# Rebased tile numbering for the second expert pass and a one-count offset on the X-accumulation semaphores

A Trainium2 kernel in raw Bass, reviewed for correctness before it was run.

## The reference

~~~python
import jax, jax.numpy as jnp
from jax import lax
import numpy as np
D_MODEL = 1024
BATCH = 1
SEQ = 256
DEPTH = 2
BRANCH_W = 512
N_BRANCH = 3
CONV_K = 3
POOL_WINDOWS = (2, 4, 8, 16)
N_POOL_GROUPS = 4
POOL_GROUP_W = BRANCH_W // N_POOL_GROUPS
N_HEADS = 8
N_KV_HEADS = 2
HEAD_DIM = 64
KV_W = N_KV_HEADS * HEAD_DIM
WINDOW = 128
BLOCK = 128
ROPE_THETA = 10000.0
NEG_INF = -1e30
D_FF = 3584
N_EXPERTS = 8
TOP_K = 2
D_FF_EXPERT = 1792
PLE_DIM = 256
EPS = 1e-6
OFF_CONV_C = BRANCH_W
OFF_CONV_U = 2 * BRANCH_W
OFF_POOL = 3 * BRANCH_W
OFF_Q = OFF_POOL + BRANCH_W
OFF_K = OFF_Q + N_HEADS * HEAD_DIM
OFF_V = OFF_K + KV_W
OFF_GATE = OFF_V + KV_W
D_IN = OFF_GATE + N_BRANCH * D_MODEL
kernel_name = 'hybrid_conv_pool_swa_moe_trunk'
def rms_norm(x, g):
    xf = x.astype(jnp.float32)
    y = xf * lax.rsqrt(jnp.mean(xf * xf, axis=-1, keepdims=True) + EPS)
    return (y * g.astype(jnp.float32)).astype(x.dtype)
def rotary(x, positions):
    half = HEAD_DIM // 2
    inv_freq = ROPE_THETA ** (-2.0 * jnp.arange(half, dtype=jnp.float32) / HEAD_DIM)
    ang = positions.astype(jnp.float32)[..., None] * inv_freq
    cos = jnp.cos(ang)[:, :, None, :]
    sin = jnp.sin(ang)[:, :, None, :]
    xf = x.astype(jnp.float32)
    x1, x2 = xf[..., :half], xf[..., half:]
    return jnp.concatenate([x1 * cos - x2 * sin, x2 * cos + x1 * sin], axis=-1).astype(x.dtype)
def short_conv_mixer(b_gate, c_gate, u, conv_w):
    v = c_gate * u
    y = lax.conv_general_dilated(
        v, conv_w.astype(v.dtype)[:, None, :], window_strides=(1,),
        padding=((CONV_K - 1, 0),), dimension_numbers=('NWC', 'WIO', 'NWC'),
        feature_group_count=BRANCH_W)
    return b_gate * y
def pool_mixer(u, pool_w, pool_scale):
    B, S, _ = u.shape
    uf = u.astype(jnp.float32).reshape(B, S, N_POOL_GROUPS, POOL_GROUP_W)
    cs = jnp.cumsum(uf, axis=1)
    cs0 = jnp.pad(cs, ((0, 0), (1, 0), (0, 0), (0, 0)))
    t1 = jnp.arange(1, S + 1)
    lo = jnp.maximum(t1[:, None] - jnp.array(POOL_WINDOWS, dtype=jnp.int32)[None, :], 0)
    g_idx = jnp.arange(N_POOL_GROUPS)[None, :]
    cs_lo = cs0[:, lo, g_idx, :]
    count = (t1[:, None] - lo).astype(jnp.float32)[None, :, :, None]
    pooled = (cs - cs_lo) / count - uf
    mixed = jnp.einsum('bsgc,gcd->bsgd', pooled.astype(u.dtype), pool_w)
    return mixed.reshape(B, S, BRANCH_W) * pool_scale
def sliding_window_attention(q, k, v, sinks):
    B, S = q.shape[0], q.shape[1]
    nb = S // BLOCK
    G = N_HEADS // N_KV_HEADS
    qb = q.reshape(B, nb, BLOCK, N_KV_HEADS, G, HEAD_DIM)
    def band(t):
        prev = jnp.pad(t, ((0, 0), (BLOCK, 0), (0, 0), (0, 0)))[:, :S]
        return jnp.concatenate(
            [prev.reshape(B, nb, BLOCK, N_KV_HEADS, HEAD_DIM),
             t.reshape(B, nb, BLOCK, N_KV_HEADS, HEAD_DIM)], axis=2)
    kb, vb = band(k), band(v)
    scores = jnp.einsum('bnqkgd,bnjkd->bnkgqj', qb, kb,
                        preferred_element_type=jnp.float32) * (HEAD_DIM ** -0.5)
    qi = jnp.arange(BLOCK)[:, None] + BLOCK
    kj = jnp.arange(2 * BLOCK)[None, :]
    dist = qi - kj
    blk = jnp.arange(nb)[:, None, None]
    valid = (dist >= 0) & (dist < WINDOW) & (blk * BLOCK - BLOCK + kj >= 0)
    scores = jnp.where(valid[None, :, None, None], scores, NEG_INF)
    sink = sinks.astype(jnp.float32).reshape(1, 1, N_KV_HEADS, G, 1, 1)
    m = jnp.maximum(jnp.max(scores, axis=-1, keepdims=True), sink)
    pexp = jnp.exp(scores - m)
    denom = jnp.sum(pexp, axis=-1, keepdims=True) + jnp.exp(sink - m)
    probs = (pexp / denom).astype(v.dtype)
    out = jnp.einsum('bnkgqj,bnjkd->bnqkgd', probs, vb)
    return out.reshape(B, S, N_HEADS * HEAD_DIM)
def token_mixing(h, positions, w_in, conv_w, pool_w, pool_scale, sinks, w_branch, w_out):
    B, S, _ = h.shape
    proj = h @ w_in
    a_b, a_c, a_u, pool_u, q, k, v, gate_logits = jnp.split(
        proj, [OFF_CONV_C, OFF_CONV_U, OFF_POOL, OFF_Q, OFF_K, OFF_V, OFF_GATE], axis=-1)
    y_conv = short_conv_mixer(a_b, a_c, a_u, conv_w)
    y_pool = pool_mixer(pool_u, pool_w, pool_scale)
    q = rotary(q.reshape(B, S, N_HEADS, HEAD_DIM), positions)
    k = rotary(k.reshape(B, S, N_KV_HEADS, HEAD_DIM), positions)
    v = v.reshape(B, S, N_KV_HEADS, HEAD_DIM)
    y_att = sliding_window_attention(q, k, v, sinks)
    branches = jnp.stack([y_conv, y_pool, y_att], axis=2)
    branches = jnp.einsum('bsrc,rcd->bsrd', branches, w_branch)
    gates = jax.nn.sigmoid(gate_logits.reshape(B, S, N_BRANCH, D_MODEL))
    merged = jnp.sum(gates * branches, axis=2)
    return merged @ w_out
def swiglu(h, w_gu, w_down, d_ff):
    gu = h @ w_gu
    return (jax.nn.silu(gu[..., :d_ff]) * gu[..., d_ff:]) @ w_down
def moe_ffn(h, w_router, w_gu, w_down):
    B, S, D = h.shape
    ht = h.reshape(B * S, D)
    logits = (ht @ w_router).astype(jnp.float32)
    top_vals, top_idx = lax.top_k(logits, TOP_K)
    top_w = jax.nn.softmax(top_vals, axis=-1)
    combine = jnp.sum(jax.nn.one_hot(top_idx, N_EXPERTS, dtype=jnp.float32) * top_w[..., None], axis=1)
    out = jnp.zeros((B * S, D), jnp.float32)
    for e in range(N_EXPERTS):
        y = swiglu(ht, w_gu[e], w_down[e], D_FF_EXPERT)
        out = out + combine[:, e:e + 1] * y.astype(jnp.float32)
    return out.astype(h.dtype).reshape(B, S, D)
def setup_inputs(seed: int = 0) -> dict:
    key = jax.random.key(seed)
    ks = jax.random.split(key, 24)
    def nrm(k, shape, scale):
        return jax.random.normal(k, shape, jnp.float32) * scale
    def gain(k, shape):
        return 1.0 + 0.01 * jax.random.normal(k, shape, jnp.float32)
    n_dense = (DEPTH + 1) // 2
    n_moe = DEPTH // 2
    return {
        'x': nrm(ks[0], (BATCH, SEQ, D_MODEL), 1.0),
        'p': nrm(ks[1], (DEPTH, BATCH, SEQ, PLE_DIM), 1.0),
        'positions': jnp.broadcast_to(jnp.arange(SEQ, dtype=jnp.int32), (BATCH, SEQ)),
        'norm_mix_g': gain(ks[2], (DEPTH, D_MODEL)),
        'w_in': nrm(ks[3], (DEPTH, D_MODEL, D_IN), D_MODEL ** -0.5),
        'conv_w': nrm(ks[4], (DEPTH, CONV_K, BRANCH_W), CONV_K ** -0.5),
        'pool_w': nrm(ks[5], (DEPTH, N_POOL_GROUPS, POOL_GROUP_W, POOL_GROUP_W), POOL_GROUP_W ** -0.5),
        'pool_scale': 1.0 + 0.1 * jax.random.normal(ks[6], (DEPTH, BRANCH_W), jnp.float32),
        'attn_sinks': nrm(ks[7], (DEPTH, N_HEADS), 1.0),
        'w_branch': nrm(ks[8], (DEPTH, N_BRANCH, BRANCH_W, D_MODEL), BRANCH_W ** -0.5),
        'w_out': nrm(ks[9], (DEPTH, D_MODEL, D_MODEL), D_MODEL ** -0.5),
        'norm_ffn_g': gain(ks[10], (DEPTH, D_MODEL)),
        'ffn_w_gu': nrm(ks[11], (n_dense, D_MODEL, 2 * D_FF), D_MODEL ** -0.5),
        'ffn_w_down': nrm(ks[12], (n_dense, D_FF, D_MODEL), D_FF ** -0.5),
        'moe_router': nrm(ks[13], (n_moe, D_MODEL, N_EXPERTS), D_MODEL ** -0.5),
        'moe_w_gu': nrm(ks[14], (n_moe, N_EXPERTS, D_MODEL, 2 * D_FF_EXPERT), D_MODEL ** -0.5),
        'moe_w_down': nrm(ks[15], (n_moe, N_EXPERTS, D_FF_EXPERT, D_MODEL), D_FF_EXPERT ** -0.5),
        'norm_ple_g': gain(ks[16], (DEPTH, D_MODEL)),
        'ple_w_proj': nrm(ks[17], (DEPTH, PLE_DIM, D_MODEL), PLE_DIM ** -0.5),
        'ple_w_gate': nrm(ks[18], (DEPTH, D_MODEL, D_MODEL), D_MODEL ** -0.5),
        'final_norm_g': gain(ks[19], (D_MODEL,)),
    }
def reference(x, p, positions, norm_mix_g, w_in, conv_w, pool_w, pool_scale, attn_sinks,
              w_branch, w_out, norm_ffn_g, ffn_w_gu, ffn_w_down, moe_router, moe_w_gu,
              moe_w_down, norm_ple_g, ple_w_proj, ple_w_gate, final_norm_g):
    for i in range(DEPTH):
        h = rms_norm(x, norm_mix_g[i])
        x = x + token_mixing(h, positions, w_in[i], conv_w[i], pool_w[i], pool_scale[i],
                             attn_sinks[i], w_branch[i], w_out[i])
        h = rms_norm(x, norm_ffn_g[i])
        if i % 2 == 0:
            x = x + swiglu(h, ffn_w_gu[i // 2], ffn_w_down[i // 2], D_FF)
        else:
            x = x + moe_ffn(h, moe_router[i // 2], moe_w_gu[i // 2], moe_w_down[i // 2])
        h = rms_norm(x, norm_ple_g[i])
        x = x + jax.nn.sigmoid(h @ ple_w_gate[i]) * (p[i] @ ple_w_proj[i])
    return rms_norm(x, final_norm_g)
_drawn_inputs = setup_inputs
def setup_inputs(seed=0):
    import zlib
    import numpy as np
    out = dict(_drawn_inputs(seed))
    spreads = {}
    factors = {'norm_mix_g': 2.716,
     'attn_sinks': 19.205,
     'norm_ffn_g': 13.046,
     'norm_ple_g': 200.0,
     'final_norm_g': 182.558,
     'p': 3.937,
     'ple_w_proj': 3.944,
     'ple_w_gate': 5.795}
    for name, (base, spread) in spreads.items():
        noise = np.random.default_rng([zlib.crc32(name.encode()), seed]).standard_normal(out[name].shape)
        drawn = base * np.exp(spread * noise) if base else spread * noise
        out[name] = __import__('jax').numpy.asarray(drawn.astype(out[name].dtype))
    for name, factor in factors.items():
        out[name] = (out[name] * factor).astype(out[name].dtype)
    return out
~~~

## The kernel before

This version passed the check below.

Parts that the change does not touch are left out, as marked.

~~~python
from contextlib import ExitStack
import numpy as np
import concourse.bass as bass
from concourse import mybir
F32 = mybir.dt.float32
F32R = mybir.dt.float32r
I32 = mybir.dt.int32
U32 = mybir.dt.uint32
ALU = mybir.AluOpType
ACT = mybir.ActivationFunctionType
AX = mybir.AxisListType
P = 128
D = 1024
SEQ = 256
NB = SEQ // P
KD = D // P
DEPTH = 2
BW = 512
CH = BW // P
HEADS, KV_HEADS, HD = 8, 2, 64
HALF = HD // 2
D_FF = 3584
EXPERTS = 8
D_FFE = 1792
PLE = 256
EPS = 1e-6
NEG = -1e30
OFF_POOL, OFF_Q, OFF_K, OFF_GATE = 1536, 2048, 2560, 2816
RAW, SPLIT = 7, 3
TILE = 2048
BODY_F = 7
BODY_TILES = 3 * BODY_F
T_CHAN = 3
T_GATE = T_CHAN + 8
T_OUT = T_GATE + 18
T_FFN = T_OUT + 4
FFN_BODIES = [D_FF // (256 * BODY_F), EXPERTS]
T_PLE = [T_FFN + BODY_TILES * n for n in FFN_BODIES]
LAYER_T0 = [0, T_PLE[0] + 5]
N_TILES = LAYER_T0[1] + T_PLE[1] + 5
# ... lines 41 to 64 left out
def trunk(nc, x, p, positions, norm_mix_g, w_in, conv_w, pool_w, pool_scale, attn_sinks, w_branch,
# ... lines 66 to 68 left out
    with ctx:
        def sb(name, shape, dt=F32):
            return ctx.enter_context(nc.sbuf_tensor(name, shape, dt))
        def sem(name):
            return ctx.enter_context(nc.semaphore(name))
        raw = sb("raw", [P, RAW, TILE])
        split = sb("split", [P, SPLIT, 2, TILE], F32R)
        X = sb("X", [P, NB, D])
        Y = sb("Y", [P, NB, D])
        M = sb("M", [P, NB, D])
# ... lines 79 to 130 left out
        G = sb("G", [P, NB, P], F32R)
        GT = sb("GT", [P, SEQ], F32R)
# ... lines 133 to 149 left out
        ps = ctx.enter_context(nc.psum_tensor("ps", [P, 8, 512], F32))
        landed = [sem(f"landed{i}") for i in range(RAW)]
        hi_ready, lo_ready, tile_used = sem("hi_ready"), sem("lo_ready"), sem("tile_used")
        consts = sem("consts")
# ... lines 154 to 181 left out
        aT_lo = [sem(f"aT_lo{i}") for i in range(3)]
        x_ffn = [sem(f"x_ffn{i}") for i in range(3)]
        logit_done, route_step, sel_ready, rank_done = (
            sem("logit_done"), sem("route_step"), sem("sel_ready"), sem("rank_done"))
        routed, yn_hi, yn_lo = sem("routed"), sem("yn_hi"), sem("yn_lo")
        g_ready = [None] + [sem(f"g_ready{i}") for i in (1, 2)]
        route_done = [None] + [sem(f"route_done{i}") for i in (1, 2)]
        gT_ready = [None] + [sem(f"gT_ready{i}") for i in (1, 2)]
        ws_ready = [None] + [sem(f"ws_ready{i}") for i in (1, 2)]
        gathered = [None] + [sem(f"gathered{i}") for i in (1, 2)]
        xe_hi = [None] + [sem(f"xe_hi{i}") for i in (1, 2)]
        xe_lo = [None] + [sem(f"xe_lo{i}") for i in (1, 2)]
        ye_hi = [None] + [sem(f"ye_hi{i}") for i in (1, 2)]
        ye_lo = [None] + [sem(f"ye_lo{i}") for i in (1, 2)]
        scattered = [None] + [sem(f"scattered{i}") for i in (1, 2)]
        landed2 = [sem(f"landed2_{i}") for i in range(RAW)]
        hi_ready2, lo_ready2, tile_used2 = sem("hi_ready2"), sem("lo_ready2"), sem("tile_used2")
        pass2_in = sem("pass2_in")
        stored = sem("stored")
        STREAMS = {1: (landed, hi_ready, lo_ready, tile_used),
                   2: (landed2, hi_ready2, lo_ready2, tile_used2)}
        def slot(t, s, n):
            return split[:, t % SPLIT, s, :].rearrange("p (k n) -> p k n", n=n)
        def raw_slot(t, n):
            return raw[:, t % RAW, :].rearrange("p (k n) -> p k n", n=n)
        def wait_product(eng, b, last, signal, n, t, i=0, per=0, stream=1):
            if b == last:
                eng.wait_ge(STREAMS[stream][3], t + 1 + i * per)
            else:
                eng.wait_ge(signal, n)
        block = ctx.enter_context(nc.Block())
        @block.sync
        def _(sp):
            def fetch(t, parts, i=0, per=0, stream=1):
                land, _, lo, _ = STREAMS[stream]
                if t >= RAW:
                    sp.wait_ge(lo, t - RAW + 1 + i * per)
                for dst, src in parts:
                    sp.dma_start(dst, src).then_inc(land[t % RAW], 32 // len(parts))
            def rows(w, k0, nk, c0, n):
                return w[k0 * P:(k0 + nk) * P, c0:c0 + n].rearrange("(k p) n -> p k n", p=P)
            def ffn(stream, t0, w_gu, w_down, d_ff, f0, i=0):
                j = 0
                for step, kind, f in body_schedule(False):
# ... lines 226 to 228 left out
                    if kind == "d":
                        src = w_down[bass.ds((f0 + f) * 256, 256), :].rearrange("(k p) n -> p k n", p=P)
                        fetch(t, [(raw_slot(t, D), src)], i, BODY_TILES, stream)
                    else:
                        k0 = 0 if kind == "a" else 4
                        parts = []
                        for s in range(2):
                            src = w_gu[k0 * P:(k0 + 4) * P, bass.ds(s * d_ff + (f0 + f) * 256, 256)]
                            parts.append((raw_slot(t, 512)[:, :, s * 256:(s + 1) * 256],
                                          src.rearrange("(k p) n -> p k n", p=P)))
                        fetch(t, parts, i, BODY_TILES, stream)
                    j += 1
            def experts(stream, t0):
                with sp.Fori(0, EXPERTS) as e:
                    gu = moe_w_gu[0, bass.ds(e, 1)].rearrange("e k n -> (e k) n")
                    dn = moe_w_down[0, bass.ds(e, 1)].rearrange("e k n -> (e k) n")
                    ffn(stream, t0, gu, dn, D_FFE, 0, e)
            for l in range(DEPTH):
                t = LAYER_T0[l]
# ... lines 248 to 255 left out
                    for nh in range(2):
                        u = t + T_GATE + 3 * (2 * r + nh)
                        for i in range(2):
                            fetch(u + i, [(raw_slot(u + i, 512),
                                           rows(w, 4 * i, 4, OFF_GATE + r * D + nh * 512, 512))])
                        fetch(u + 2, [(raw_slot(u + 2, 512), rows(w_branch[l, r], 0, CH, nh * 512, 512))])
                for i in range(4):
                    fetch(t + T_OUT + i, [(raw_slot(t + T_OUT + i, D), rows(w_out[l], 2 * i, 2, 0, D))])
                if l == 0:
                    with sp.Fori(0, FFN_BODIES[0]) as i:
                        ffn(1, t + T_FFN, ffn_w_gu[0], ffn_w_down[0], D_FF, i * BODY_F, i)
                else:
                    experts(1, t + T_FFN)
                    sp.wait_ge(routed, 1)
                    more = sp.value_load(more_i[0:1, 0:1], min_val=0, max_val=1)
                    with sp.If(more > 0):
                        sp.wait_ge(lo_ready, t + T_PLE[1])
                        experts(2, 0)
                        sp.wait_ge(lo_ready2, EXPERTS * BODY_TILES)
                u = t + T_PLE[l]
                fetch(u, [(raw_slot(u, D), rows(ple_w_proj[l], 0, 2, 0, D))])
                for i in range(4):
                    fetch(u + 1 + i, [(raw_slot(u + 1 + i, D), rows(ple_w_gate[l], 2 * i, 2, 0, D))])
            for b in range(NB):
                sp.wait_ge(y_ready, 6 * NB + b + 1)
                sp.dma_start(out[0, b * P:(b + 1) * P, :], Y[:, b, :]).then_inc(stored, 16)
            sp.wait_ge(stored, 16 * NB)
        gains = [norm_mix_g[0:1, :], norm_ffn_g[0:1, :], norm_ple_g[0:1, :],
                 norm_mix_g[1:2, :], norm_ffn_g[1:2, :], norm_ple_g[1:2, :],
                 final_norm_g.rearrange("(a n) -> a n", a=1)]
        def on_all(row):
            return row.broadcast_to([P, row.shape[-1]])
        @block.gpsimd
        def _(pool):
            pool.dma_start(X[:, :, :], x[0].rearrange("(b p) n -> p b n", p=P)).then_inc(x_in, 16)
            pool.dma_start(g_row[:, :], on_all(gains[0])).then_inc(g_in, 16)
# ... lines 292 to 356 left out
        def _(act):
            done = [0]
            def chain(ins):
                done[0] += 1
                ins.then_inc(act_step, 1)
                act.wait_ge(act_step, done[0])
            def split_hi(t, i=0, per=0, stream=1):
                land, hi, _, used = STREAMS[stream]
                visits = BODY_TILES // RAW if per else 0
                act.wait_ge(land[t % RAW], 32 * (t // RAW + 1) + i * (32 * visits))
                if t >= SPLIT:
                    act.wait_ge(used, t - SPLIT + 1 + i * per)
                act.activation(split[:, t % SPLIT, 0, :], raw[:, t % RAW, :], ACT.Copy).then_inc(hi, 1)
            def turn_hi(n):
                for half in range(2):
# ... lines 372 to 377 left out
            def softmax_exp(l, u):
# ... lines 379 to 386 left out
                ins.then_inc(exped, 1)
            def body(s, nb, moe, t0, i, last_split):
                stream = 2 if s == 2 else 1
                aT = aT_moe if moe else aT_dense
                j = 0
                for step, kind, f in body_schedule(moe):
                    if step == "tile":
                        if j + 2 < BODY_TILES + last_split:
                            split_hi(t0 + j + 2, i, BODY_TILES, stream)
                        j += 1
                    elif step == "swiglu":
                        for b in range(nb):
                            wait_product(act, b, nb - 1, gu_done, f + 1 + i * BODY_F, t0 + j - 1, i,
                                         BODY_TILES, stream)
                            bank = 4 + (f % 2 if moe else b)
                            act.activation(sg[:, b, 0:256], ps[:, bank, 0:256], ACT.Silu
                                           ).then_inc(silu_ready[s], 1)
                    elif step == "turn":
                        act.wait_ge(a_turned[s], f + 1 + i * BODY_F)
                        act.activation(aT[:, f % 2, 0], ps[:, 6 + f % 2, 0:nb * SEQ].rearrange(
                            "p (k n) -> p k n", k=2), ACT.Copy).then_inc(aT_hi[s], 1)
                    elif step == "route":
# ... lines 409 to 411 left out
                        gather_hi(s, 2 + i * 2)
                    elif step == "close" and moe:
                        act.wait_ge(STREAMS[stream][3], t0 + BODY_TILES + i * BODY_TILES)
                        act.wait_ge(ws_ready[s], 1 + i)
                        for nh in range(2):
                            act.activation(ye[:, 0, nh * 512:(nh + 1) * 512], ps[:, nh, :], ACT.Copy,
                                           scale=w_slot[:, 0:1]).then_inc(ye_hi[s], 1)
            def gather_hi(s, n):
                for half in range(2):
                    act.wait_ge(gathered[s], n + half + 1)
                    act.activation(xe[:, 0, 4 * half:4 * half + 4, :],
                                   ps[:, 2 + half, :].rearrange("p (k n) -> p k n", k=4), ACT.Copy
                                   ).then_inc(xe_hi[s], 1)
            def experts(s, t0):
                gather_hi(s, 0)
                if s == 2:
                    act.wait_ge(tile_used, LAYER_T0[1] + T_PLE[1])
                    for t in range(2):
                        split_hi(t, stream=2)
                with act.Fori(0, EXPERTS - 1) as e:
                    body(s, 1, True, t0, e, 2)
                body(s, 1, True, t0, EXPERTS - 1, 0)
            act.wait_ge(rope_ang, 1)
            act.activation(sin2[:, :, 1, :], ang[:, 0], ACT.Sin).then_inc(rope_ready, 1)
            act.activation(sin2[:, :, 0, :], ang[:, 0], ACT.Sin, scale=-1.0).then_inc(rope_ready, 1)
            act.activation(cos1[:, :, :], ang[:, 1], ACT.Sin).then_inc(rope_ready, 1)
            split_hi(0)
            split_hi(1)
            for l in range(DEPTH):
                t0 = LAYER_T0[l]
                act.wait_ge(p_turned, l + 1)
                act.activation(pT[:, 0], ps[:, 5, :].rearrange("p (k n) -> p k n", k=2), ACT.Copy
                               ).then_inc(pT_hi, 1)
                turn_hi(4 * l)
                for j in range(T_CHAN):
                    split_hi(t0 + j + 2)
                for b in range(NB):
                    wait_product(act, b, NB - 1, kv_done, l + 1, t0 + 2)
                    act.activation(v_sb[:, b, :], ps[:, b, P:2 * P], ACT.Copy).then_inc(v_ready, 1)
                for j in range(8):
                    split_hi(t0 + T_CHAN + j + 2)
                    if j < 2:
                        act.wait_ge(tile_used, t0 + T_CHAN + j + 1)
# ... lines 455 to 472 left out
                for c in range(6):
                    for step in range(3):
                        split_hi(t0 + T_GATE + 3 * c + step + 2)
                        at = 3 * c + step
                        if at == 0:
# ... lines 478 to 499 left out
                turn_hi(4 * l + 1)
                for i in range(4):
                    split_hi(t0 + T_OUT + i + 2)
                turn_hi(4 * l + 2)
                if l == 0:
                    with act.Fori(0, FFN_BODIES[0]) as i:
                        body(0, NB, False, t0 + T_FFN, i, 2)
                else:
                    act.wait_ge(y_ready, NB * 5)
                    act.activation(yn[:, 0], Y[:, :, :], ACT.Copy).then_inc(yn_hi, 1)
                    for b in range(NB):
                        act.wait_ge(sel_ready, b + 1)
                        act.activation(wts[:, b, 1:2], wts[:, b, 0:1], ACT.Exp).then_inc(route_step, 1)
                    experts(1, t0 + T_FFN)
                    act.wait_ge(routed, 1)
                    more = act.value_load(more_i[0:1, 0:1], min_val=0, max_val=1)
                    with act.If(more > 0):
                        experts(2, 0)
                        act.wait_ge(tile_used2, EXPERTS * BODY_TILES)
                u = t0 + T_PLE[l]
                if l:
                    split_hi(u)
                    split_hi(u + 1)
                split_hi(u + 2)
                for b in range(NB):
                    wait_product(act, b, NB - 1, proj_done, l + 1, u)
                    act.activation(M[:, b, :].rearrange("p (h n) -> p h n", h=2), ps[:, 4 * b:4 * b + 2, :],
                                   ACT.Copy).then_inc(proj_out, 1)
                turn_hi(4 * l + 3)
                for i in range(4):
                    if u + 3 + i < N_TILES:
                        split_hi(u + 3 + i)
                for b in range(NB):
                    wait_product(act, b, NB - 1, pg_done, l + 1, u + 4)
                    if b:
                        act.wait_ge(x_ple, NB * l + b)
                    act.activation(sg[:, :, :], ps[:, 2 * b:2 * b + 2, :], ACT.Sigmoid).then_inc(psig, 1)
        @block.vector
        def _(dve):
            done = [0]
            def chain(ins):
                done[0] += 1
                ins.then_inc(dve_step, 1)
                dve.wait_ge(dve_step, done[0])
            def split_lo(t, i=0, per=0, stream=1):
                _, hi, lo, _ = STREAMS[stream]
                dve.wait_ge(hi, t + 1 + i * per)
                dve.tensor_tensor(split[:, t % SPLIT, 1, :], raw[:, t % RAW, :],
                                  split[:, t % SPLIT, 0, :].bitcast(F32), ALU.subtract).then_inc(lo, 1)
            def norm(n):
# ... lines 550 to 621 left out
            def gather_lo(s, n):
                for half in range(2):
                    dve.wait_ge(xe_hi[s], n + half + 1)
                    ks = slice(4 * half, 4 * half + 4)
                    dve.tensor_tensor(xe[:, 1, ks, :], ps[:, 2 + half, :].rearrange("p (k n) -> p k n", k=4),
                                      xe[:, 0, ks, :].bitcast(F32), ALU.subtract).then_inc(xe_lo[s], 1)
            def body(s, nb, moe, t0, i, last_split):
                stream = 2 if s == 2 else 1
                aT = aT_moe if moe else aT_dense
                j = 0
                for step, kind, f in body_schedule(moe):
                    if step == "tile":
                        if j + 2 < BODY_TILES + last_split:
                            split_lo(t0 + j + 2, i, BODY_TILES, stream)
                        j += 1
                    elif step == "swiglu":
                        for b in range(nb):
                            dve.wait_ge(silu_ready[s], nb * f + b + 1 + i * (nb * BODY_F))
                            bank = 4 + (f % 2 if moe else b)
                            dve.tensor_tensor(tmp[:, b * 256:(b + 1) * 256], ps[:, bank, 256:512],
                                              sg[:, b, 0:256], ALU.mult).then_inc(act_ready[s], 1)
                    elif step == "turn":
                        dve.wait_ge(aT_hi[s], f + 1 + i * BODY_F)
                        dve.tensor_tensor(aT[:, f % 2, 1], ps[:, 6 + f % 2, 0:nb * SEQ].rearrange(
                            "p (k n) -> p k n", k=2), aT[:, f % 2, 0].bitcast(F32), ALU.subtract
                            ).then_inc(aT_lo[s], 1)
                    elif step == "scatter":
                        dve.wait_ge(scattered[s], f + 1 + i * NB)
                        add_to_x(f, 2, x_ffn[s])
                    elif step == "route":
                        dve.wait_ge(gT_ready[s], 2 + i)
                        dve.tensor_copy(w_slot[:, :], ps[:, 2, SEQ:SEQ + 1]).then_inc(ws_ready[s], 1)
                        build_g(s, i + 1 + (EXPERTS if s == 2 else 0), g_ready[s])
                    elif step == "gather":
                        gather_lo(s, 2 + i * 2)
                    elif step == "close" and moe:
                        for nh in range(2):
                            dve.wait_ge(ye_hi[s], nh + 1 + i * 2)
                            cols = slice(nh * 512, (nh + 1) * 512)
                            dve.scalar_tensor_tensor(out=ye[:, 1, cols], in0=ps[:, nh, :],
                                                     scalar=w_slot[:, 0:1], in1=ye[:, 0, cols].bitcast(F32),
                                                     op0=ALU.mult, op1=ALU.subtract).then_inc(ye_lo[s], 1)
                    elif step == "close":
                        for b in range(nb):
                            wait_product(dve, b, nb - 1, down_done, 1 + i, t0 + BODY_TILES - 1, i, BODY_TILES)
                            add_to_x(b, 2 * b, x_ffn[s])
            def experts(s, t0):
                dve.memset(ye[:, :, :].bitcast(U32), 0).then_inc(ye_lo[s], 2)
                dve.memset(GT[:, :].bitcast(U32), 0).then_inc(gT_ready[s], 1)
                build_g(s, 0 if s == 1 else EXPERTS, g_ready[s])
                gather_lo(s, 0)
                if s == 2:
                    for t in range(2):
                        split_lo(t, stream=2)
                with dve.Fori(0, EXPERTS - 1) as e:
                    body(s, 1, True, t0, e, 2)
                body(s, 1, True, t0, EXPERTS - 1, 0)
                for b in range(NB):
                    dve.wait_ge(scattered[s], EXPERTS * NB + b + 1)
                    add_to_x(b, 2, x_ffn[s])
            PI = float(np.pi)
            def parts(value, bits, count):
                got = []
                for _ in range(count):
                    e = int(np.floor(np.log2(abs(value))))
                    q = 2.0 ** (e - bits + 1)
                    got.append(float(np.floor(value / q) * q))
                    value -= got[-1]
                return got
            dve.wait_ge(pos_in, 32)
            chain(dve.tensor_copy(pos_f[:, :], pos_i[:, :]))
# ... lines 693 to 710 left out
            for l in range(DEPTH):
                t0 = LAYER_T0[l]
                norm(3 * l)
                if l == 0:
                    split_lo(0)
                    split_lo(1)
                dve.wait_ge(pT_hi, l + 1)
                dve.tensor_tensor(pT[:, 1], ps[:, 5, :].rearrange("p (k n) -> p k n", k=2),
                                  pT[:, 0].bitcast(F32), ALU.subtract).then_inc(pT_lo, 1)
                turn_lo(4 * l)
                for j in range(2):
                    split_lo(t0 + j + 2)
                if l == 0:
                    dve.wait_ge(rope_ready, 3)
                for b in range(NB):
                    wait_product(dve, b, NB - 1, q_done, l + 1, t0 + 1)
                    rotate(ps[:, 4 + b, :], [q_rot[:, b, :].rearrange("p (h d) -> p h d", h=HEADS)], HEADS, b, 4 * l + b)
                split_lo(t0 + 4)
                for b in range(NB):
                    wait_product(dve, b, NB - 1, kv_done, l + 1, t0 + 2)
# ... lines 731 to 734 left out
                for j in range(8):
                    split_lo(t0 + T_CHAN + j + 2)
                    cs = slice(2 * (j % 2), 2 * (j % 2) + 2)
                    if j in (2, 3):
# ... lines 739 to 784 left out
                for c in range(6):
                    for step in range(3):
                        split_lo(t0 + T_GATE + 3 * c + step + 2)
                        at = 3 * c + step
                        if at == 0:
# ... lines 790 to 819 left out
                        if at == 8:
                            for h in range(2):
                                dve.wait_ge(att_hi, 2 * l + h + 1)
                                dve.tensor_tensor(brv[:, 5, 2 * h:2 * h + 2, :],
                                                  ps[:, 2 + h, :].rearrange("p (c n) -> p c n", c=2),
                                                  brv[:, 4, 2 * h:2 * h + 2, :].bitcast(F32), ALU.subtract
                                                  ).then_inc(att_lo, 1)
                turn_lo(4 * l + 1)
                for i in range(4):
                    split_lo(t0 + T_OUT + i + 2)
                for b in range(NB):
                    wait_product(dve, b, NB - 1, out_done, l + 1, t0 + T_OUT + 3)
                    add_to_x(b, 2 * b, x_out)
                dve.wait_ge(x_out, NB * (l + 1))
                norm(3 * l + 1)
                turn_lo(4 * l + 2)
                if l == 0:
                    with dve.Fori(0, FFN_BODIES[0]) as i:
                        body(0, NB, False, t0 + T_FFN, i, 2)
                    dve.wait_ge(x_ffn[0], NB * FFN_BODIES[0])
                else:
                    dve.wait_ge(yn_hi, 1)
                    dve.tensor_tensor(yn[:, 1], Y[:, :, :], yn[:, 0].bitcast(F32), ALU.subtract
                                      ).then_inc(yn_lo, 1)
                    for b in range(NB):
                        dve.wait_ge(logit_done, b + 1)
                        chain(dve.tensor_copy(logit[:, b, :], ps[:, 4 + b, 0:EXPERTS]))
                        chain(dve.max(top[:, b, :], logit[:, b, :]))
                        chain(dve.max_index(topi[:, b, :], top[:, b, :], logit[:, b, :]))
                        chain(dve.tensor_copy(topf[:, b, :], topi[:, b, :]))
                        for k in range(2):
                            ins = dve.tensor_scalar(hot[:, b, k, :], slot_row[:, 0:EXPERTS],
                                                    topf[:, b, k:k + 1], None, ALU.is_equal)
                        chain(ins)
                        chain(dve.tensor_tensor(sel[:, b, :], hot[:, b, 0, :], hot[:, b, 1, :], ALU.add))
                        dve.tensor_tensor(wts[:, b, 0:1], top[:, b, 1:2], top[:, b, 0:1], ALU.subtract
                                          ).then_inc(sel_ready, 1)
# ... lines 857 to 867 left out
                    dve.wait_ge(rank_done, 1)
                    for b in range(NB):
                        chain(dve.scalar_tensor_tensor(out=rank[:, b, 0:EXPERTS],
                                                       in0=ps[:, 6, b * 8:(b + 1) * 8], scalar=1.0,
                                                       in1=sel[:, b, :], op0=ALU.add, op1=ALU.mult))
                        chain(dve.tensor_scalar(rank[:, b, 0:EXPERTS], rank[:, b, 0:EXPERTS], -1.0, None,
                                                ALU.add))
                        chain(dve.tensor_scalar(rank[:, b, EXPERTS:2 * EXPERTS], rank[:, b, 0:EXPERTS],
                                                -float(P), None, ALU.add))
                    chain(dve.memset(rank[:, :, 2 * EXPERTS:], -1.0))
                    chain(dve.tensor_copy(load[:, :], ps[:, 6, 16:24]))
                    chain(dve.tensor_reduce(most[:, 0:1], load[:, :], AX.X, ALU.max))
                    chain(dve.tensor_scalar(most[:, 1:2], most[:, 0:1], float(P), None, ALU.is_gt))
                    dve.tensor_copy(more_i[:, :], most[:, 1:2]).then_inc(routed, 1)
                    experts(1, t0 + T_FFN)
                    more = dve.value_load(more_i[0:1, 0:1], min_val=0, max_val=1)
                    with dve.If(more > 0):
                        experts(2, 0)
                        dve.wait_ge(tile_used2, EXPERTS * BODY_TILES)
                        dve.wait_ge(x_ffn[2], NB * (EXPERTS + 1))
                    dve.wait_ge(x_ffn[1], NB * (EXPERTS + 1))
                u = t0 + T_PLE[l]
                if l:
                    split_lo(u)
                    split_lo(u + 1)
                norm(3 * l + 2)
                split_lo(u + 2)
                turn_lo(4 * l + 3)
                for i in range(4):
                    if u + 3 + i < N_TILES:
                        split_lo(u + 3 + i)
                for b in range(NB):
                    dve.wait_ge(psig, NB * l + b + 1)
                    dve.wait_ge(proj_out, NB * l + b + 1)
                    if b:
                        dve.wait_ge(x_ple, NB * l + b)
                    chain(dve.tensor_tensor(halves(tmp[:, :]), sg[:, :, :], halves(M[:, b, :]), ALU.mult))
                    dve.tensor_tensor(X[:, b, :], X[:, b, :], tmp[:, :], ALU.add).then_inc(x_ple, 1)
# ... lines 906 to 908 left out
        def _(pe):
# ... lines 910 to 976 left out
            def body(s, nb, moe, t0, i):
                stream = 2 if s == 2 else 1
                _, _, lo, used = STREAMS[stream]
                lhs = xe if moe else hT
                aT = aT_moe if moe else aT_dense
                j = 0
                for step, kind, f in body_schedule(moe):
                    if step == "tile":
                        t = t0 + j
                        pe.wait_ge(lo, t + 1 + i * BODY_TILES)
                        if kind in "ab":
                            k0 = 0 if kind == "a" else 4
                            if moe and kind == "a" and f == 0:
                                pe.wait_ge(xe_lo[s], 2 + i * 2)
                            for b in range(nb):
                                bank = 4 + (f % 2 if moe else b)
                                if kind == "a" and moe and f >= 2:
                                    pe.wait_ge(act_ready[s], f - 1 + i * BODY_F)
                                if kind == "a" and not moe and f >= 1:
                                    pe.wait_ge(act_ready[s], nb * (f - 1) + b + 1 + i * (nb * BODY_F))
                                for k in range(4):
                                    for m, (sl, sr) in enumerate(((0, 0), (0, 1), (1, 0))):
                                        ins = pe.matmul(ps[:, bank, :], lhs[:, sl, k0 + k, tokens(b)],
                                                        slot(t, sr, 512)[:, k, :],
                                                        start=kind == "a" and k + m == 0,
                                                        stop=kind == "b" and k == 3 and m == 2)
                                if kind == "b" and b < nb - 1:
                                    ins.then_inc(gu_done, 1)
                        else:
                            pe.wait_ge(aT_lo[s], f + 1 + i * BODY_F)
                            if f == 0 and not moe:
                                pe.wait_ge(x_ffn[s], i * nb)
                            for b in range(nb):
                                for nh in range(2):
                                    for k in range(2):
                                        for m, (sl, sr) in enumerate(((0, 0), (0, 1), (1, 0))):
                                            ins = pe.matmul(ps[:, 2 * b + nh, :],
                                                            aT[:, f % 2, sl, k, tokens(b)],
                                                            slot(t, sr, D)[:, k, nh * 512:(nh + 1) * 512],
                                                            start=f == 0 and k + m == 0,
                                                            stop=f == BODY_F - 1 and k == 1 and m == 2)
                                if f == BODY_F - 1 and b < nb - 1:
                                    ins.then_inc(down_done, 1)
                        ins.then_inc(used, 1)
                        j += 1
                    elif step == "turn":
                        pe.wait_ge(act_ready[s], nb * (f + 1) + i * (nb * BODY_F))
                        for k in range(2):
                            for b in range(nb):
                                ins = pe.transpose(ps[:, 6 + f % 2, (k * nb + b) * P:(k * nb + b + 1) * P],
                                                   tmp[:, b * 256 + k * P:b * 256 + (k + 1) * P], ident[:, :])
                        ins.then_inc(a_turned[s], 1)
                    elif step == "scatter":
                        if f == 0:
                            pe.wait_ge(ye_lo[s], 2 + i * 2)
                            pe.wait_ge(gT_ready[s], 1 + i)
                        scatter(s, f, NB * i + f)
                    elif step == "route":
                        pe.wait_ge(x_ffn[s], NB + i * NB)
                        for b in range(NB):
                            pe.transpose(ps[:, 2, tokens(b)], G[:, b, :].bitcast(F32), ident[:, :])
                        for b in range(NB):
                            ins = pe.matmul(ps[:, 2, SEQ:SEQ + 1], G[:, b, :].bitcast(F32),
                                            comb[:, b, bass.ds(i + (EXPERTS if s == 2 else 0), 1)],
                                            start=b == 0, stop=b == NB - 1)
                        ins.then_inc(route_done[s], 1)
                    elif step == "gather":
                        pe.wait_ge(g_ready[s], 2 + i)
                        pe.wait_ge(gT_ready[s], 2 + i)
                        gather(s)
            def scatter(s, b, n):
                pe.wait_ge(x_ffn[s], n)
                for nh in range(2):
                    for k in range(2):
                        ins = pe.matmul(ps[:, 2 + nh, :], GT[:, tokens(b)], ye[:, k, nh * 512:(nh + 1) * 512],
                                        start=k == 0, stop=k == 1)
                ins.then_inc(scattered[s], 1)
            def gather(s):
                for k in range(KD):
                    for m, (b, part) in enumerate(((0, 0), (0, 1), (1, 0), (1, 1))):
                        ins = pe.matmul(ps[:, 2 + k // 4, k % 4 * P:(k % 4 + 1) * P],
                                        yn[:, part, b, k * P:(k + 1) * P], G[:, b, :],
                                        start=m == 0, stop=m == 3)
                    if k % 4 == 3:
                        ins.then_inc(gathered[s], 1)
            def experts(s, t0):
                pe.wait_ge(g_ready[s], 1)
                if s == 1:
                    pe.wait_ge(yn_lo, 1)
# ... lines 1066 to 1074 left out
            for l in range(DEPTH):
# ... lines 1076 to 1177 left out
                        if 2 <= at <= 7:
                            att_turn(l, at - 2)
                        if 1 <= at <= 6:
                            att_scores(l, at - 1)
                        if at == 15:
                            turn(4 * l + 1, M, 0, lambda b: (merged, 12 * l + 8 + b + 1))
                turn(4 * l + 1, M, 1, lambda b: (merged, 12 * l + 10 + b + 1))
                for i in range(4):
                    if i == 0:
                        pe.wait_ge(hT_lo, 16 * l + 8)
                    wide(t0 + T_OUT + i, i, 4, hT, (0, 2), out_done)
                for half in range(2):
                    turn(4 * l + 2, Y, half, lambda b: (y_ready, NB * (3 * l + 1) + b + 1))
                pe.wait_ge(hT_lo, 16 * l + 12)
                if l == 0:
                    with pe.Fori(0, FFN_BODIES[0]) as i:
                        body(0, NB, False, t0 + T_FFN, i)
                    pe.wait_ge(x_ffn[0], NB * FFN_BODIES[0])
                else:
                    for b in range(NB):
                        for k in range(KD):
                            for s in range(2):
                                ins = pe.matmul(ps[:, 4 + b, 0:EXPERTS], hT[:, s, k, tokens(b)].bitcast(F32),
                                                router_sb[:, k, :], start=k + s == 0, stop=k + s == KD)
                        ins.then_inc(logit_done, 1)
                    pe.wait_ge(sel_ready, NB)
                    pe.matmul(ps[:, 6, 0:8], below[:, :], sel[:, 0, :], start=True, stop=True)
                    pe.matmul(ps[:, 6, 8:16], ones[:, :], sel[:, 0, :], start=True, stop=False)
                    pe.matmul(ps[:, 6, 8:16], below[:, :], sel[:, 1, :], start=False, stop=True)
                    pe.matmul(ps[:, 6, 16:24], ones[:, :], sel[:, 0, :], start=True, stop=False)
                    pe.matmul(ps[:, 6, 16:24], ones[:, :], sel[:, 1, :], start=False, stop=True
                              ).then_inc(rank_done, 1)
                    experts(1, t0 + T_FFN)
                    more = pe.value_load(more_i[0:1, 0:1], min_val=0, max_val=1)
                    with pe.If(more > 0):
                        pe.wait_ge(x_ffn[1], NB * (EXPERTS + 1))
                        experts(2, 0)
                        pe.wait_ge(x_ffn[2], NB * (EXPERTS + 1))
                    pe.wait_ge(x_ffn[1], NB * (EXPERTS + 1))
                u = t0 + T_PLE[l]
                wide(u, 0, 1, pT, (0, 4), proj_done)
                for half in range(2):
                    turn(4 * l + 3, Y, half, lambda b: (y_ready, NB * (3 * l + 2) + b + 1))
                pe.wait_ge(hT_lo, 16 * l + 16)
                pe.wait_ge(proj_out, NB * (l + 1))
                for i in range(4):
                    wide(u + 1 + i, i, 4, hT, (0, 2), pg_done)
_INS = ["x", "p", "positions", "norm_mix_g", "w_in", "conv_w", "pool_w", "pool_scale", "attn_sinks",
        "w_branch", "w_out", "norm_ffn_g", "ffn_w_gu", "ffn_w_down", "moe_router", "moe_w_gu",
        "moe_w_down", "norm_ple_g", "ple_w_proj", "ple_w_gate", "final_norm_g"]
def kernel(**inputs):
    import concourse.bacc as bacc
    from concourse.bass_utils import run_bass_kernel_spmd as run
    nc = bacc.Bacc("TRN2", target_bir_lowering=False, num_devices=1, dynamic_dma_scratch_size=4096)
    arrays = {name: np.ascontiguousarray(inputs[name]) for name in _INS}
    arrays["inv_freq"] = (np.float32(10000.0) ** (
        np.float32(-2.0) * np.arange(HALF, dtype=np.float32) / np.float32(HD))).astype(np.float32)[None, :]
    args = [nc.dram_tensor(f"{n}_dram", a.shape, mybir.dt.from_np(a.dtype), kind="ExternalInput").ap()
            for n, a in arrays.items()]
    out = nc.dram_tensor("out_dram", (1, SEQ, D), F32, kind="ExternalOutput").ap()
# ... lines 1238 to 1241 left out
~~~

## The change

The optional second pass over the experts used to number its weight tiles from 0, so the build-time guards `if t >= RAW` and `if t >= SPLIT` dropped slot-reuse waits that later loop trips need. The pass now starts at tile `BODY_TILES`, and its four kinds of stream semaphore are advanced by one body's worth of counts so that every trip emits the same waits. The `x_ffn` semaphores likewise get one starting count, so the first trip waits for 1 instead of 0. The unused `pass2_in` semaphore is removed.

~~~diff
--- before.py
+++ after.py
@@ -195,9 +195,8 @@
         ye_lo = [None] + [sem(f"ye_lo{i}") for i in (1, 2)]
         scattered = [None] + [sem(f"scattered{i}") for i in (1, 2)]
         landed2 = [sem(f"landed2_{i}") for i in range(RAW)]
         hi_ready2, lo_ready2, tile_used2 = sem("hi_ready2"), sem("lo_ready2"), sem("tile_used2")
-        pass2_in = sem("pass2_in")
         stored = sem("stored")
         STREAMS = {1: (landed, hi_ready, lo_ready, tile_used),
                    2: (landed2, hi_ready2, lo_ready2, tile_used2)}
         def slot(t, s, n):
@@ -269,10 +268,12 @@
                     sp.wait_ge(routed, 1)
                     more = sp.value_load(more_i[0:1, 0:1], min_val=0, max_val=1)
                     with sp.If(more > 0):
                         sp.wait_ge(lo_ready, t + T_PLE[1])
-                        experts(2, 0)
-                        sp.wait_ge(lo_ready2, EXPERTS * BODY_TILES)
+                        for land in landed2:
+                            sp.sem_inc(land, 32 * (BODY_TILES // RAW))
+                        experts(2, BODY_TILES)
+                        sp.wait_ge(lo_ready2, (EXPERTS + 1) * BODY_TILES)
                 u = t + T_PLE[l]
                 fetch(u, [(raw_slot(u, D), rows(ple_w_proj[l], 0, 2, 0, D))])
                 for i in range(4):
                     fetch(u + 1 + i, [(raw_slot(u + 1 + i, D), rows(ple_w_gate[l], 2 * i, 2, 0, D))])
@@ -425,10 +426,11 @@
             def experts(s, t0):
                 gather_hi(s, 0)
                 if s == 2:
                     act.wait_ge(tile_used, LAYER_T0[1] + T_PLE[1])
+                    act.sem_inc(hi_ready2, BODY_TILES)
                     for t in range(2):
-                        split_hi(t, stream=2)
+                        split_hi(BODY_TILES + t, stream=2)
                 with act.Fori(0, EXPERTS - 1) as e:
                     body(s, 1, True, t0, e, 2)
                 body(s, 1, True, t0, EXPERTS - 1, 0)
             act.wait_ge(rope_ang, 1)
@@ -513,10 +515,10 @@
                     experts(1, t0 + T_FFN)
                     act.wait_ge(routed, 1)
                     more = act.value_load(more_i[0:1, 0:1], min_val=0, max_val=1)
                     with act.If(more > 0):
-                        experts(2, 0)
-                        act.wait_ge(tile_used2, EXPERTS * BODY_TILES)
+                        experts(2, BODY_TILES)
+                        act.wait_ge(tile_used2, (EXPERTS + 1) * BODY_TILES)
                 u = t0 + T_PLE[l]
                 if l:
                     split_hi(u)
                     split_hi(u + 1)
@@ -665,15 +667,17 @@
                         for b in range(nb):
                             wait_product(dve, b, nb - 1, down_done, 1 + i, t0 + BODY_TILES - 1, i, BODY_TILES)
                             add_to_x(b, 2 * b, x_ffn[s])
             def experts(s, t0):
+                dve.sem_inc(x_ffn[s], 1)
                 dve.memset(ye[:, :, :].bitcast(U32), 0).then_inc(ye_lo[s], 2)
                 dve.memset(GT[:, :].bitcast(U32), 0).then_inc(gT_ready[s], 1)
                 build_g(s, 0 if s == 1 else EXPERTS, g_ready[s])
                 gather_lo(s, 0)
                 if s == 2:
+                    dve.sem_inc(lo_ready2, BODY_TILES)
                     for t in range(2):
-                        split_lo(t, stream=2)
+                        split_lo(BODY_TILES + t, stream=2)
                 with dve.Fori(0, EXPERTS - 1) as e:
                     body(s, 1, True, t0, e, 2)
                 body(s, 1, True, t0, EXPERTS - 1, 0)
                 for b in range(NB):
@@ -833,11 +837,12 @@
                 dve.wait_ge(x_out, NB * (l + 1))
                 norm(3 * l + 1)
                 turn_lo(4 * l + 2)
                 if l == 0:
+                    dve.sem_inc(x_ffn[0], 1)
                     with dve.Fori(0, FFN_BODIES[0]) as i:
                         body(0, NB, False, t0 + T_FFN, i, 2)
-                    dve.wait_ge(x_ffn[0], NB * FFN_BODIES[0])
+                    dve.wait_ge(x_ffn[0], 1 + NB * FFN_BODIES[0])
                 else:
                     dve.wait_ge(yn_hi, 1)
                     dve.tensor_tensor(yn[:, 1], Y[:, :, :], yn[:, 0].bitcast(F32), ALU.subtract
                                       ).then_inc(yn_lo, 1)
@@ -881,12 +886,12 @@
                     dve.tensor_copy(more_i[:, :], most[:, 1:2]).then_inc(routed, 1)
                     experts(1, t0 + T_FFN)
                     more = dve.value_load(more_i[0:1, 0:1], min_val=0, max_val=1)
                     with dve.If(more > 0):
-                        experts(2, 0)
-                        dve.wait_ge(tile_used2, EXPERTS * BODY_TILES)
-                        dve.wait_ge(x_ffn[2], NB * (EXPERTS + 1))
-                    dve.wait_ge(x_ffn[1], NB * (EXPERTS + 1))
+                        experts(2, BODY_TILES)
+                        dve.wait_ge(tile_used2, (EXPERTS + 1) * BODY_TILES)
+                        dve.wait_ge(x_ffn[2], 1 + NB * (EXPERTS + 1))
+                    dve.wait_ge(x_ffn[1], 1 + NB * (EXPERTS + 1))
                 u = t0 + T_PLE[l]
                 if l:
                     split_lo(u)
                     split_lo(u + 1)
@@ -1004,9 +1009,9 @@
                                     ins.then_inc(gu_done, 1)
                         else:
                             pe.wait_ge(aT_lo[s], f + 1 + i * BODY_F)
                             if f == 0 and not moe:
-                                pe.wait_ge(x_ffn[s], i * nb)
+                                pe.wait_ge(x_ffn[s], 1 + i * nb)
                             for b in range(nb):
                                 for nh in range(2):
                                     for k in range(2):
                                         for m, (sl, sr) in enumerate(((0, 0), (0, 1), (1, 0))):
@@ -1031,9 +1036,9 @@
                             pe.wait_ge(ye_lo[s], 2 + i * 2)
                             pe.wait_ge(gT_ready[s], 1 + i)
                         scatter(s, f, NB * i + f)
                     elif step == "route":
-                        pe.wait_ge(x_ffn[s], NB + i * NB)
+                        pe.wait_ge(x_ffn[s], 1 + NB + i * NB)
                         for b in range(NB):
                             pe.transpose(ps[:, 2, tokens(b)], G[:, b, :].bitcast(F32), ident[:, :])
                         for b in range(NB):
                             ins = pe.matmul(ps[:, 2, SEQ:SEQ + 1], G[:, b, :].bitcast(F32),
@@ -1044,9 +1049,9 @@
                         pe.wait_ge(g_ready[s], 2 + i)
                         pe.wait_ge(gT_ready[s], 2 + i)
                         gather(s)
             def scatter(s, b, n):
-                pe.wait_ge(x_ffn[s], n)
+                pe.wait_ge(x_ffn[s], 1 + n)
                 for nh in range(2):
                     for k in range(2):
                         ins = pe.matmul(ps[:, 2 + nh, :], GT[:, tokens(b)], ye[:, k, nh * 512:(nh + 1) * 512],
                                         start=k == 0, stop=k == 1)
@@ -1191,9 +1196,9 @@
                 pe.wait_ge(hT_lo, 16 * l + 12)
                 if l == 0:
                     with pe.Fori(0, FFN_BODIES[0]) as i:
                         body(0, NB, False, t0 + T_FFN, i)
-                    pe.wait_ge(x_ffn[0], NB * FFN_BODIES[0])
+                    pe.wait_ge(x_ffn[0], 1 + NB * FFN_BODIES[0])
                 else:
                     for b in range(NB):
                         for k in range(KD):
                             for s in range(2):
@@ -1209,12 +1214,13 @@
                               ).then_inc(rank_done, 1)
                     experts(1, t0 + T_FFN)
                     more = pe.value_load(more_i[0:1, 0:1], min_val=0, max_val=1)
                     with pe.If(more > 0):
-                        pe.wait_ge(x_ffn[1], NB * (EXPERTS + 1))
-                        experts(2, 0)
-                        pe.wait_ge(x_ffn[2], NB * (EXPERTS + 1))
-                    pe.wait_ge(x_ffn[1], NB * (EXPERTS + 1))
+                        pe.wait_ge(x_ffn[1], 1 + NB * (EXPERTS + 1))
+                        pe.sem_inc(tile_used2, BODY_TILES)
+                        experts(2, BODY_TILES)
+                        pe.wait_ge(x_ffn[2], 1 + NB * (EXPERTS + 1))
+                    pe.wait_ge(x_ffn[1], 1 + NB * (EXPERTS + 1))
                 u = t0 + T_PLE[l]
                 wide(u, 0, 1, pT, (0, 4), proj_done)
                 for half in range(2):
                     turn(4 * l + 3, Y, half, lambda b: (y_ready, NB * (3 * l + 2) + b + 1))
~~~

## The check

The check is the build for the chip, then a run in the instruction-level simulator with its race detector on. The run must end, and the outputs must be finite and agree with the reference within bounds. The ways it can end:

A. it passes
B. a data race: two accesses to the same memory (SBUF, PSUM or DRAM) that nothing orders, a PSUM bank conflict among them
C. a semaphore race: a wait that different increments can meet, or an increment or clear that is not ordered with a wait and can change what the wait sees
D. deadlock or hang: instructions wait on each other for ever, whether the build finds the cycle, the simulator stops, or the run times out
E. NaN or inf turns up in an output or on the way
F. wrong values: finite, but they differ from the reference by more than the check allows
G. a read of memory that was never written or still holds another tile's data, or an access out of bounds
H. the build refuses the kernel: no space, an operand or instruction that the hardware rules do not allow, or a check of the builder such as low-precision accumulation
I. the chip stops the program with an error

## The review, before the run

**What runs.** The stream-2 code sits under `If(more > 0)`, taken only when some expert receives more than 128 of 256 tokens. With top-2 of 8 the mean load is 64. Tokens are random and the gain factors do not favour an expert, so the branch is very unlikely to run. The parts that certainly execute are the three x_ffn edits: the DVE `sem_inc`, the shifted PE waits and the shifted DVE waits. All of it must still build.

**x_ffn[0], dense layer.** DVE adds 1 before its loop. Two trips then give `NB` add_to_x each, for a total of 1 + 4 = 5. PE waits `1 + i * nb`, which is 1 then 3, and at the end both engines wait `1 + NB * FFN_BODIES[0]` = 5. The value 3 needs both adds of trip 0, the same protection of banks 0 to 3 as before. DVE's increment follows `turn_lo(4 * l + 2)`. PE has already waited `hT_lo` at that point, and DVE needs no PE work between the two, so no cycle appears.

**x_ffn[1], expert layer.** `dve.sem_inc(x_ffn[s], 1)` opens `experts`. Eight trips of two scatters plus the final two give 18 adds, for a total of 19.
- `scatter` waits `1 + n`. At i=0 this is 1 then 2, and at i=7 it is 15 then 16.
- `route` waits `1 + NB + i * NB`, which is 3 at i=0, after both adds of that trip.
- The closing waits are `1 + NB * (EXPERTS + 1)` = 19.
- The closing scatters in the omitted PE lines go through the same `scatter`, so they inherit the offset.

**Semaphore ordering.** All x_ffn counts come from DVE. The explicit increment precedes the first add in program order, so no threshold can be met by a different mix of increments. The first-trip wait formerly asked for 0, so the new count stands for no data and need not be a completion signal.

**Second pass, if taken.** 21 is a multiple of both `RAW` = 7 and `SPLIT` = 3, so the slots are unchanged.
- landed2: each of the seven gets 32·3 = 96. `split_hi(21)` waits 32·(21//7+1) = 128, which is 96 plus one fetch. Tile 42 in trip 0 waits 224 = 96 + 4·32.
- lo_ready2: fetches 21 to 27 wait 15 to 21, met by DVE's increment of 21. Tile 28 waits 22, the split of tile 21. The final wait is 9·21 = 189 = 21 + 168.
- tile_used2: ACT waits 19, 20 and 21 for its first three splits, all met by PE's increment. Tile 24 waits 22, the first real use. The `close` wait is 42 at i=0.
- hi_ready2: DVE waits 22 for tile 21, which is 21 plus the first activation.

**Second pass, deadlock.** PE raises tile_used2 before its gather. ACT raises hi_ready2 after gather_hi. DVE raises lo_ready2 after gather_lo, and SP fetches only then. None of the increments depends on a stream-2 fetch, so no cycle forms. SP still waits `lo_ready` at 281 and ACT waits `tile_used` at 281 before shared slots are reused.

**Leaving the pass.** SP waits 189 on lo_ready2; ACT and DVE wait 189 on tile_used2. `raw` and `split` are therefore free before stream 1 resumes.

**Buffers, shapes, numerics.** No tile, bank, operand or dtype changes. The expression form `1 + i * nb` matches others already built, such as `t + 1 + i * BODY_TILES`. In the visible code `pass2_in` appears only in its definition.

**Least trusted place.** `sp.sem_inc(land, 32 * (BODY_TILES // RAW))` raises a DMA semaphore from the sequencer. The Trainium skill, page "DMA: Bandwidth & Descriptors", advises a dedicated semaphore that is 0 at first DMA use and waits in multiples of 16. The counts stay multiples of 16, but the first fetch sees 96. A builder check there, or an unsupported `sem_inc`, would be a refusal. In simulation the line is probably skipped. A smaller doubt is an omitted line that waits on x_ffn without the new offset; the visible users are all shifted consistently.

Chances: A 86%, B 3%, C 3%, D 2%, E 0.5%, F 1%, G 0.5%, H 3.5%, I 0.5%.

Forecast: A

## The result

The version passed the check.

## Which parts matter

Each of these was run through the same check:

- the change without its part at lines 199 to 274 (from `pass2_in = sem("pass2_in")`) of the kernel before: passed the check
- the change without its part at lines 837 to 888 (from `with dve.Fori(0, FFN_BODIES[0]) as i:`) of the kernel before: deadlocked ("DeadlockException: Deadlock detected! / simulate(): machine quiescent with 45 timeline(s) still parked — deadlock: /   core 0 I-1039: parked on SemWait { wait: SyncWait { sync_type: semaphore, id: 121, ant_name: Some("ms_ready"), wait_mode: sem_ge_imm, wait_value: Some(5), wait_reg: None }, receive_overhead_ns: 35 }")
- the change without its part at lines 1048 to 1216 (from `pe.wait_ge(x_ffn[s], n)`) of the kernel before: failed with a data race ("PsumBankConflict: PSUM bank conflict (core 0): DVE READ(ps) and the earlier PE WRITE(ps) both use PSUM bank 2, partitions 0-31, and nothing orders them: the earlier instruction is PE instruction #3579 and engine DVE is only synchronized with PE instructions through #3565. Two engines may not access one 2048-byte PSUM bank within the same 32-partition quadrant at the same time, reads included and whether or not their bytes overlap (here partitions 0-127 on PE and 0-127 on DVE): the bank is one single-ported RAM per partition and the hardware does not arbi")

## Why

**The part that runs is the x_ffn offset.** DVE is the only engine that raises `x_ffn[0]` and `x_ffn[1]` in the lines shown. It adds one count before the first `add_to_x` on each of them. In the dense layer that gives 1 + 2·2 = 5, which both engines await as `1 + NB * FFN_BODIES[0]`. In the expert layer it gives 1 + 2·9 = 19, awaited as `1 + NB * (EXPERTS + 1)`. Each visible wait rose by the same one, so each still demands the same number of adds.

**The count must be supplied.** In code order, PE's `pe.wait_ge(x_ffn[s], 1 + i * nb)` stands before the down-projection matmuls. `down_done` is raised only at `f == BODY_F - 1`. On DVE, `wait_product(dve, b, nb - 1, down_done, ...)` stands before `add_to_x(b, 2 * b, x_ffn[s])`. At trip 0, PE waits for 1.

Without `dve.sem_inc(x_ffn[0], 1)`, PE would wait for a DVE count, and DVE's first count would lie behind those PE matmuls. The run without lines 837 to 888 deadlocked. That part also holds other edits: the closing waits stand later in code order, and the second-pass edits lie under the `If`. The missing increment therefore explains the hang. The printed line names a wait for `ms_ready` at 5, one of 45 parked timelines. It fits a downstream waiter, but the code of `ms_ready` is left out above.

**The waits must be raised with it.** The scatters of both token blocks write banks 2 and 3, and DVE reads them with `add_to_x(f, 2, x_ffn[s])`. In trip 0 the scatter of block 1 has n = 1. With `pe.wait_ge(x_ffn[s], 1 + n)` it waits for 2, the starting count plus the add of block 0.

With plain `n` it waits for 1, which the starting count meets alone. PE may then overwrite bank 2 while DVE's read is unordered with it. The run without lines 1048 to 1216 failed with a conflict that fits this: "DVE READ(ps) and the earlier PE WRITE(ps) both use PSUM bank 2". The scatter of block 0 is less exposed in later trips. `route` in the preceding trip already waits `1 + NB + i * NB`, and that edit remained in the run.

**The second pass did not execute.** The run without lines 199 to 274 passed. In it SP would call `experts(2, 0)` with no increment of `landed2`, giving each slot 24·32 = 768. ACT's last split, tile 41 at i = 7, waits 32·6 + 7·96 = 864. Had the branch been entered, the run could not have passed. So on the check's inputs `more` was 0.

By count alone the new numbers fit:
- `landed2` starts at 96, and tile 21 waits for 128.
- The `lo_ready2` and `tile_used2` totals reach 21 + 168 = 189, the final waits.
- 21 is a multiple of both `RAW` and `SPLIT`, so the slots do not move.
- Slot hand-over from stream 1 rests on `sp.wait_ge(lo_ready, t + T_PLE[1])` and ACT's wait on `tile_used`, both at 281.

The second pass's run-time behaviour is not run. The pass does show that its instructions, `sp.sem_inc` among them, build.

**Not settled.** No left-out run isolates the increment in DVE's `experts`, the dense PE wait or the `route` wait. The part at lines 1048 to 1216 also lowers PE's closing waits on `x_ffn[0]` and `x_ffn[1]`, so that run does not isolate `scatter`, and the printed conflict is not tied to a particular trip. The PE lines of the closing scatters are left out above.

## On a chip

The second pass never executed in the simulator, so its shifted counts and the `sem_inc` on `landed2` before the first fetch are untried on either. The Trainium skill, page "DMA: Bandwidth & Descriptors", says a DMA semaphore must be 0 at first DMA use, and this code starts `landed2` at 96. That departs from the page's rule, and what a chip does then is shown by nothing above.

## The review in hindsight

The review forecast A and was right. The step that decided it was splitting the change into what certainly runs and what lies under `If(more > 0)`, then counting `x_ffn` to 5 and 19 against every visible wait. The runs with a part left out support both halves. The offset breaks when either side is missing, and the SP half of the second pass can be removed unnoticed.

"In simulation the line is probably skipped" was an estimate from the mean load of 64 tokens. The first left-out run confirms it, because 768 supplied against 864 awaited could not have passed.

The doubt about a builder refusal of `sem_inc` was fair before the result, and the build closed it. No flaw shows in the parts that ran. The counts for the second pass remain hand arithmetic, and the pass did not test them.

## What to carry to other kernels

When a semaphore gets a starting count, list every wait on it and raise each by the same amount. Here a missing increment deadlocked, and a group of waits left at the old number let PE write a PSUM bank with nothing to order the write against DVE's read. For each wait, take the starting count off and check which real increments it still demands: a wait left at the old number demands fewer in every trip where that number is above 0, and not just where the starting count meets it alone. A pass says nothing about the run-time behaviour of code under a branch the inputs do not take, so count that code by hand or supply inputs that enter it.
